# A change to a kernel

A Trainium2 kernel in raw Bass. Each change is traced through the code before it is run; then its result is given, and at the end why.

## The inputs

From the reference program:

~~~python
D_MODEL = 1024
BATCH = 1
SEQ = 256
DEPTH = 2
MEM_LEN = 256
BRANCH_WIDTH = D_MODEL // 2
N_BRANCH = 4
RWKV_HEAD_DIM = 64
RWKV_HEADS = BRANCH_WIDTH // RWKV_HEAD_DIM
RWKV_LORA = 64
RWKV_GN_EPS = 64e-5
MLA_NOPE = 64
MLA_ROPE = 32
MLA_V = 64
MLA_HEADS = BRANCH_WIDTH // MLA_V
MLA_Q_LORA = 3 * D_MODEL // 8
MLA_KV_LORA = D_MODEL // 4
ROPE_THETA = 10000.0
Q_BLOCK = 128
CONV_KERNEL = 31
XATTN_HEADS = 4
XATTN_HEAD_DIM = BRANCH_WIDTH // XATTN_HEADS
DEEPNORM_ALPHA = (2.0 * DEPTH) ** 0.25
DEEPNORM_BETA = (8.0 * DEPTH) ** -0.25
LN_EPS = 1e-5
RMS_EPS = 1e-6
MASK_VALUE = -1e30
RWKV_SHIFT_COLS = 3 * BRANCH_WIDTH + 2 * RWKV_LORA
SPLIT_SIZES = (
    RWKV_SHIFT_COLS, BRANCH_WIDTH,
    MLA_Q_LORA, MLA_KV_LORA, MLA_ROPE, BRANCH_WIDTH,
    2 * BRANCH_WIDTH, BRANCH_WIDTH,
    BRANCH_WIDTH, BRANCH_WIDTH,
    N_BRANCH * D_MODEL,
)
SPLIT_POINTS = tuple(int(s) for s in np.cumsum(SPLIT_SIZES)[:-1])
IN_COLS = int(sum(SPLIT_SIZES))
CTX_LEN = 256
def setup_inputs(seed=0):
    out = dict(first_inputs(seed))
    for name, value in second_inputs(seed + 1).items():
        if name != "x":
            out[name + "_2"] = value
    return out
def setup_inputs(seed=0):
    import zlib
    import numpy as np
    out = dict(_drawn_inputs(seed))
    spreads = {}
    factors = {'mem': 6.805,
     'b_gate': 8.0,
     'rwkv_w2': 8.0,
     'rwkv_a0': 8.0,
     'rwkv_a2': 2.935,
     'rwkv_k_k': 8.0,
     'rwkv_k_a': 8.0,
     'rwkv_lnx_g': 8.0,
     'rwkv_lnx_b': 8.0,
     'mla_q_norm': 8.0,
     'mla_w_uq': 4.362,
     'mla_kv_norm': 8.0,
     'mla_w_ukv': 3.08,
     'conv_b': 8.0,
     'conv_ln_g': 8.0,
     'conv_ln_b': 8.0,
     'xattn_w_mem_kv': 6.552,
     'b_mod_2': 2.957,
     'g_pre_2': 8.0,
     'g_post_2': 8.0,
     'na_rpb_2': 8.0,
     'swa_sink_2': 8.0}
    for name, (base, spread) in spreads.items():
        noise = np.random.default_rng([zlib.crc32(name.encode()), seed]).standard_normal(out[name].shape)
        drawn = base * np.exp(spread * noise) if base else spread * noise
        out[name] = __import__('jax').numpy.asarray(drawn.astype(out[name].dtype))
    for name, factor in factors.items():
        out[name] = (out[name] * factor).astype(out[name].dtype)
    return out
~~~

## The kernel

This version passes the check below. Parts that the changes do not touch are left out, as marked.

~~~python
import math
from contextlib import ExitStack
import numpy as np
import concourse.bass as bass
from concourse import mybir
F32 = mybir.dt.float32
F32R = mybir.dt.float32r
I32 = mybir.dt.int32
ALU = mybir.AluOpType
ACT = mybir.ActivationFunctionType
AX = mybir.AxisListType
P = 128
D = 1024
KD = D // P
T = 256
NT = T // P
DEPTH = 2
W = 512
KW = W // P
# ... lines 20 to 29 left out
def feeds(*names):
    for name in names:
        PANEL[name] = len(PANEL)
def turn(bank, *names):
    for name in names:
        USE[name] = (bank, TURNS[bank])
        TURNS[bank] += 1
def stream_of_a_layer():
    def rows(w):
        feeds(*[("mod", 4 * w + n) for n in range(4)])
        for b in range(2):
# ... lines 41 to 98 stand in the diff
DECAY = math.exp(-0.5)
U_CV, U_CG, U_QL, U_KVL, U_PE, U_XQ = 0, 4, 8, 11, 13, 14
U_R, U_K, U_V, U_L = 18, 22, 26, 30
U_GR, U_GM, U_GC, U_GX = 32, 36, 40, 44
N_UNITS = 48
# ... lines 104 to 157 left out
def first_model(nc, io, x_tok, mod, out=None):
    with ExitStack() as ctx:
# ... lines 160 to 163 left out
        hT = sb("hT", [P, N_UNITS, T])
# ... lines 165 to 170 left out
        brT = sb("brT", [P, 4 * KW, T])
# ... lines 172 to 177 left out
        ext = sb("ext", [P, 15, T])
# ... lines 179 to 183 left out
        bank = ctx.enter_context(nc.psum_tensor("m1_bank", [P, 8, 512], F32))
# ... lines 185 to 190 left out
        def v(name, i=0, rows=slice(0, P)):
            return vec[rows, VEC1[name] + i:VEC1[name] + i + 1]
        def A(i):
            return bank[:, 2 + i, :]
        ident = c("ident")
        eps6, eps5, eps_gn, eps_ln = (small[:, n:n + 1] for n in range(180, 184))
        ln_rows = hT[:, 20:28, :].rearrange("p u t -> p (u t)")
        mrow = ext[:, 10:14, :].rearrange("p k t -> p (k t)")
# ... lines 199 to 202 left out
        lat_sq, lat_n = ext[:, 0:5, :], ext[:, 5:10, :]
        lat_std, lat_var, lat_tmp = hT[:, 4:6, :], hT[:, 6:8, :], ext[:, 0:2, :]
# ... lines 205 to 208 left out
        conv_sq = hT[:, U_CV:U_CV + 4, :]
        pm, sw, sa = units(0, 13), units(13, 4), units(17, 4)
        cum, Pi, Pn, Pp = units(21, 4), units(25, 4), units(29, 4), units(33, 4)
        kk, k2, rsq = units(37, 4), units(41, 4), units(45, 4)
        AR = wk(49, 16).rearrange("p (g i s t) -> p g i s t", g=4, i=2, s=4)
        Bf, Kf = units(65, 4), units(69, 4)
        Btm = hT[:, 14:18, :].rearrange("p u t -> p (u t)").rearrange("p (i c) -> p i c", c=W)
        Ktm = hT[:, 18:22, :].rearrange("p u t -> p (u t)").rearrange("p (i c) -> p i c", c=W)
        Vtm = hT[:, 22:26, :].rearrange("p u t -> p (u t)").rearrange("p (i c) -> p i c", c=W)
        bv = hT[:, 26:30, :]
        S = hT[:, 30:32, :].rearrange("p n (g v) -> p n g v", g=4)
        X = hT[:, 36:44, :].rearrange("p u t -> p (u t)").rearrange("p (i h s c) -> p i h s c", i=NT, h=HEADS, s=2)
# ... lines 221 to 225 left out
        UX = wk(32, 4).rearrange("p (s h c) -> p s h c", s=2, h=HEADS)
        UA, UV = wk(32, 2), wk(34, 2)
        MT = wk(36, 4).rearrange("p (c g k) -> p c g k", c=2, g=4)
        Y = hT[:, 44:48, :].rearrange("p u t -> p (u t)").rearrange("p (i c) -> p i c", c=W)
# ... lines 230 to 236 stand in the diff
            "xT_ps xT_sb xT_split high_in split_in branches_read mem_in conv_h conv_pad conv_sg conv_acc mean_ps cen_in csq_in var_ps "
            "cstd_in cnorm conv_act conv_done lat_sq_in lat_ps lat_std lat_n_in q_ps k_ps v_ps q_sb rope_in v_sb kpe_in "
            "sc_ps sm_in exp_in p_in pt_ps pt_sb o_ps o_done ang_in trig_in mixed tanh_in wa_ps wa_in "
            "kk_in ksq_in knorm_ps knorm_in rwkv_f tm_ps tm_in rk_in bonus_ps prod_ps prod_in pow_ps0 pow_ps1 pow_dve0 pow_dve1 pow_act0 pow_act1 "
# ... lines 241 to 276 left out
        def _(pe):
# ... lines 278 to 280 left out
            with pe.Fori(0, DEPTH) as l:
# ... lines 282 to 289 left out
                def mod_rows(w):
                    for v in range(2 * w, 2 * w + 2):
                        for half in range(2):
                            wt = panel(("mod", 2 * v + half)).rearrange("p (k c) -> p k c", c=512)
                            if half == 0:
                                out = free(("row", v))
                            for k in range(4):
                                last = mm(out[32 * k:32 * k + 32, :], cact[:, 4 * half + k, :], wt[:, k, :],
                                          start=(half == 0), stop=(half == 1))
                            last.then_inc(s["panel_used"], 1)
                def mod_columns(w):
                    for v in range(2 * w, 2 * w + 2):
                        b, k = USE[("row", v)]
                        pe.wait_ge(bank_free[b], l * TURNS[b] + k + 2)
                    out = free(("col", w))
                    for u in range(8):
                        last = mm(out[:, 2 * u:2 * u + 2], mrow[:, u * P:(u + 1) * P], c("sum4", 2), start=True, stop=True)
                    last.then_inc(s["mcol_ps"], 1)
                def gate(q, p):
                    w = panel(("gate", q, p)).rearrange("p (u k c) -> p u k c", u=2, k=KD)
                    out = free(("gate", q, p))
                    for u in range(2):
                        for k in range(KD):
                            last = mm(out[:, u * T:(u + 1) * T], w[:, u, k, :], xF[:, k, :], start=(k == 0), stop=(k == KD - 1))
                    last.then_inc(s["panel_used"], 1)
                def branch(q):
                    w = panel(("branch", q)).rearrange("p (u k c) -> p u k c", u=4, k=KW)
                    for u in range(4):
                        if u % 2 == 0:
                            out = free(("branch", q, u // 2))
                        for k in range(KW):
                            last = mm(out[:, (u % 2) * T:(u % 2 + 1) * T], w[:, u, k, :], brT[:, (q // 2) * 4 + k, :],
                                      start=(k == 0), stop=(k == KW - 1))
                    last.then_inc(s["panel_used"], 1)
# ... lines 324 to 364 left out
                for n in range(24):
# ... lines 366 to 376 left out
                            last = mm(A(0)[:, 0:T], c("ones"), conv[:, k, :], start=(k == 0), stop=(k == KW - 1))
                        last.then_inc(s["mean_ps"], 1)
                    if n == 21:
                        pe.wait_ge(s["csq_in"], l + 1)
# ... lines 381 to 391 stand in the diff
                        for b in range(24)]
                w_uk = w29[:, 1024:2048].rearrange("p (k h c) -> p k h c", k=2, h=HEADS)
                for h in range(HEADS):
                    if h == 2:
# ... lines 396 to 401 left out
                    elif h == 6:
                        last.then_inc(s["panel_used"], 1)
                for h in range(HEADS):
                    if h == 4:
                        pe.wait_ge(s["q_sb"], 2 * l + 1)
                        pe.wait_ge(s["rope_in"], 2 * l + 1)
                    out = A((5, 0, 1, 2)[h // 2])[0:64, (h % 2) * T:(h % 2 + 1) * T]
                    for k in range(2):
# ... lines 410 to 416 stand in the diff
                panel(("lat", 3))
                for i in range(NT):
                    for k in range(2):
                        last = mm(A(3 + i), lat_n[:, 3 + k, i * P:(i + 1) * P], w[:, k * W:(k + 1) * W],
# ... lines 421 to 424 left out
                for a in range(4):
# ... lines 426 to 431 left out
                    for h in range(nh):
                        out = A(h // 2)[:, (h % 2) * T:(h % 2 + 1) * T]
                        if a < 2:
                            last = mm(out, qf[0:96, h, i * P:(i + 1) * P], kf[0:96, h, :], start=True, stop=True)
                        else:
# ... lines 437 to 459 stand in the diff
                    for h in range(nh):
                        for kt in range(2):
                            if a < 2:
                                last = mm(A(4)[(h % 2) * 64:(h % 2 + 1) * 64, (h // 2) * P:(h // 2 + 1) * P],
                                          vm[:, kt, h * 64:(h + 1) * 64], probT[:, 2 * h + kt, :],
                                          start=(kt == 0), stop=(kt == 1))
                            else:
# ... lines 467 to 476 stand in the diff
                    rows = slice(half * 64, half * 64 + 64)
                    for k in range(KW):
# ... lines 479 to 501 stand in the diff
                        pe.wait_ge(s["tm_in"], 4 * l + 1)
                    for i in range(NT):
                        for k in range(KW):
                            last = transpose(A((2 * n) % 4 + i)[:, k * P:(k + 1) * P], src[:, k, i * P:(i + 1) * P])
# ... lines 506 to 508 left out
                for k in range(KW):
                    last = mm(A(4 + k // 2)[:, (k % 2) * T:(k % 2 + 1) * T], c("head_ones"), rsq[:, k, :],
# ... lines 511 to 526 left out
                for i in range(NT):
# ... lines 528 to 531 left out
                    for g in range(4):
# ... lines 533 to 535 left out
                        rhs = AR[:, g, i, :, :].rearrange("p s t -> p (s t)")
                        mm(A(b), Bf[:, g, i * P:(i + 1) * P], rhs, start=True, stop=True)
                        mm(A(b + 1), Kf[:, g, i * P:(i + 1) * P], rhs, start=True, stop=True)
                        for par in range(2):
# ... lines 540 to 549 stand in the diff
                        heads4(q, ND, NTD, 3 * q + 1).then_inc(pow_ps[q], 1)
                    for h in range(HEADS):
                        last = mm(A(5)[:, h * 64:(h + 1) * 64], MKT[:, h, :], Vtm[:, i, h * 64:(h + 1) * 64],
                                  start=True, stop=True)
# ... lines 554 to 581 left out
                    for q in range(2):
                        pe.wait_ge(pow_dve[q], k * dve_n[q] + 8)
                        for h in range(4 * q, 4 * q + 4):
                            last = mm(A(3 * q)[:, (h % 4) * P:(h % 4 + 1) * P], U[:, h, :],
# ... lines 586 to 594 stand in the diff
                    for g in range(4):
                        for ch in chunks:
                            rows = slice(64 * ch, 64 * ch + 64)
                            last = mm(A(1 + ch)[:, g * P:(g + 1) * P], UA[rows, g * P:(g + 1) * P],
                                      Btm[rows, i, g * P:(g + 1) * P], start=True, stop=True)
# ... lines 600 to 605 left out
                    for ch in chunks:
                        rows = slice(64 * ch, 64 * ch + 64)
                        for h in range(HEADS):
                            at = slice(h * 64, (h + 1) * 64)
                            out_ = A(4 + ch)[64 * (h % 2):64 * (h % 2) + 64, (h // 2) * 64:(h // 2 + 1) * 64]
                            mm(out_, Btm[rows, i, at], UV[rows, at], start=h < 2, stop=False, skip_group_check=True)
                            mm(out_, Ktm[rows, i, at], Vtm[rows, i, at], start=False, stop=False, skip_group_check=True)
                    for h in range(HEADS):
# ... lines 614 to 620 stand in the diff
                        rows = slice(64 * ch, 64 * ch + 64)
                        pe.wait_ge(s["st_in"], 4 * l + n1 + 1)
                        if n1 < 3:
                            for g in range(4):
# ... lines 625 to 627 left out
                               start=False, stop=True, skip_group_check=True).then_inc(s["st_ps"], 1)
                        if ch == 0:
                            pe.wait_ge(s["zt_in"], k + 1)
                        for h in range(HEADS):
# ... lines 632 to 639 stand in the diff
                        last = transpose(A(4 + k // 2)[:, (k % 2) * T + i * P:(k % 2) * T + (i + 1) * P],
                                         Y[:, i, k * P:(k + 1) * P])
                last.then_inc(s["yt_ps"], 1)
                gate(1, 1)
                pe.wait_ge(s["rw_done"], l + 1)
                branch(0)
                branch(1)
# ... lines 647 to 657 left out
        def _(act):
# ... lines 659 to 665 left out
            a_(cact[:, :, 0:2], cin[:, :, :], ACT.Silu).then_inc(s["c_act"], 1)
            with act.Fori(0, DEPTH) as l:
                def used(name):
                    act.wait_ge(s["panel_used"], l * PANELS1 + PANEL[name] + 1)
                def mod_rows(w):
                    for v in range(2 * w, 2 * w + 2):
                        used(("mod", 2 * v + 1))
                        b = USE[("row", v)][0]
                        a_(mrow[:, (v % 2) * 512:(v % 2 + 1) * 512], bank[:, b, :], ACT.Copy).then_inc(bank_free[b], 1)
                def mod_columns(w):
                    act.wait_ge(s["mcol_ps"], l * PAIRS + w + 1)
                    b = USE[("col", w)][0]
                    a_(mod[:, bass.ds(l * 144 + 16 * w, 16)], bank[:, b, 0:16], ACT.Copy).then_inc(bank_free[b], 1)
                def gate(q, p):
                    t = MERGE_ORDER.index(q)
                    if p == 0 and t >= 2:
                        act.wait_ge(s["merged"], 8 * l + t - 1)
                    used(("gate", q, p))
                    for u in range(2):
                        at = q * 4 + p * 2 + u
                        last = a_(sgate(t)[:, 2 * p + u, :], bank[:, p, u * T:(u + 1) * T], ACT.Tanh,
                                  bias=half_b[:, at:at + 1], scale=0.5)
                    last.then_inc(bank_free[p], 1)
                    if p == 1:
                        act.drain()
                        act.sem_inc(s["sig_in"], 1)
# ... lines 692 to 713 left out
                for n in range(24):
# ... lines 715 to 717 left out
                    a_(hT[:, 2 * n:2 * n + 2, :], bank[:, n % 2, :].rearrange("p (u t) -> p u t", t=T),
                       ACT.Copy if n < 16 else ACT.Silu).then_inc(bank_free[n % 2], 1)
                    if 2 * n + 2 == U_CG + 4:
                        act.drain()
                        a_(hT[:, U_CG:U_CG + 4, :], hT[:, U_CG:U_CG + 4, :], ACT.Sigmoid).then_inc(s["conv_sg"], 1)
                    if n == 6:
                        act.drain()
                        a_(lat_sq, hT[:, U_QL:U_QL + 5, :], ACT.Square).then_inc(s["lat_sq_in"], 1)
# ... lines 726 to 730 left out
                        last.then_inc(s["lat_std"], 1)
                    if n == 20:
                        act.wait_ge(s["cen_in"], l + 1)
                        a_(conv_sq, conv, ACT.Square).then_inc(s["csq_in"], 1)
# ... lines 735 to 747 stand in the diff
                last.then_inc(s["conv_act"], 1)
                for n in range(2):
                    act.wait_ge(s["q_ps"], 2 * l + n + 1)
# ... lines 751 to 753 left out
                    last.then_inc(s["q_sb"], 1)
                for n in range(2):
                    act.wait_ge(s["k_ps"], 2 * l + n + 1)
# ... lines 757 to 763 stand in the diff
                last.then_inc(s["v_sb"], 1)
# ... lines 765 to 772 stand in the diff
                        last = a_(prob[:, h * T:(h + 1) * T], src, ACT.Exp, bias=small[:, h:h + 1], scale=sc,
                                  accum_out=small[:, 8 + h:9 + h])
                    last.then_inc(s["exp_in"], 1)
                    if a == 0:
# ... lines 777 to 797 stand in the diff
                for k in range(KW):
                    last = a_(sa[:, k, :], A(2 + k // 2)[:, (k % 2) * T:(k % 2 + 1) * T], ACT.Sigmoid, bias=v("a0", k))
# ... lines 800 to 818 stand in the diff
                        last = a_(dst[:, i, :], A((2 * n) % 4 + i), ACT.Copy)
                    last.then_inc(s["tm_in"], 1)
                act.wait_ge(s["tm_ps"], 4 * l + 4)
                for par in range(2):
                    last = a_(X[:, :, par::2, 0, :], A(2 + par).rearrange("p (i g c) -> p i g c", i=NT, g=4), ACT.Copy)
                last.then_inc(s["tm_in"], 1)
                def four(x):
                    return x.rearrange("p (h t) -> p h t", t=P)
                for i in range(NT):
                    k = 2 * l + i
                    hs = [slice(4 * q, 4 * q + 4) for q in range(2)]
# ... lines 830 to 836 stand in the diff
                        act.wait_ge(pow_ps[q], k * 9 + 2)
                        a_(mats(0, 2, 3)[:, :, hs[q], :], bank[:, 2 + 3 * q:4 + 3 * q, :].rearrange("p b (h t) -> p b h t", t=P),
                           ACT.Copy).then_inc(pow_act[q], 1)
                    for q in range(2):
# ... lines 841 to 863 stand in the diff
                              bias=v("lnx_b", k), scale=v("lnx_g", k))
                last.then_inc(s["yaff_in"], 1)
                gate(1, 1)
# ... lines 867 to 871 left out
        def _(dve):
# ... lines 873 to 906 left out
            with dve.Fori(0, DEPTH) as l:
# ... lines 908 to 913 left out
                def merge(q):
                    t = MERGE_ORDER.index(q)
                    u0 = 4 * (q % 2)
                    dve.wait_ge(s["sig_in"], 8 * l + t + 1)
                    dve.wait_ge(s["panel_used"], l * PANELS1 + PANEL[("branch", q)] + 1)
                    for j in range(2):
                        to = mg[:, u0 + 2 * j:u0 + 2 * j + 2, :] if t < 2 else sgate(t)[:, 2 * j:2 * j + 2, :]
                        V.scalar_tensor_tensor(to, sgate(t)[:, 2 * j:2 * j + 2, :], 1.0, bank[:, j, :].rearrange("p (u t) -> p u t", t=T),
                                               ALU.add, ALU.mult).then_inc(bank_free[j], 1)
                    dve.drain()
                    if t >= 2:
                        V.tensor_tensor(mg[:, u0:u0 + 4, :], mg[:, u0:u0 + 4, :], sgate(t), ALU.add)
                        dve.drain()
                    dve.sem_inc(s["merged"], 1)
# ... lines 928 to 931 left out
                V.tensor_tensor(padded[:, :, CONV_K - 1:], hT[:, U_CV:U_CV + 4, :], hT[:, U_CG:U_CG + 4, :], ALU.mult)\
# ... lines 933 to 953 left out
                V.reciprocal(lat_std, lat_std)
                refine(dve, V, lat_std, lat_var, lat_tmp)
                for j in range(5):
                    g = v("q_norm", j) if j < 3 else v("kv_norm", j - 3)
                    last = V.scalar_tensor_tensor(lat_n[:, j, :], hT[:, U_QL + j, :], g, lat_std[:, j // 3, :],
# ... lines 959 to 967 left out
                V.reciprocal(padded[:, 1, 0:T], padded[:, 0, 0:T])
# ... lines 969 to 972 left out
                V.tensor_tensor(kpe_tmp[lo, 0, :], hT[hi, U_PE, :], sinb[hi, :], ALU.mult)
                V.tensor_tensor(kpe_tmp[lo, 1, :], hT[lo, U_PE, :], cosb[lo, :], ALU.mult)
# ... lines 975 to 991 left out
                V.tensor_tensor(brT[:, 8:12, :], conv, hT[:, U_GC:U_GC + 4, :], ALU.mult).then_inc(s["conv_done"], 1)
                for a in range(4):
# ... lines 994 to 1008 left out
                        V.tensor_scalar(small[:, 0:4], small[:, 0:4], 128 ** -0.5, None, ALU.mult).then_inc(s["sm_in"], 1)
                    dve.wait_ge(s["exp_in"], 4 * l + a + 1)
                    V.reciprocal(small[:, 16:16 + nh], small[:, 8:8 + nh])
# ... lines 1012 to 1019 stand in the diff
                                    hT[:, gu:gu + 4, i * P:(i + 1) * P], ALU.mult).then_inc(s["o_done"], 1)
                n13 = M_L + 1
                V.tensor_tensor(pm[:, :, 1:T], hT[:, U_R:U_R + n13, 0:T - 1], hT[:, U_R:U_R + n13, 1:T], ALU.subtract)
                V.tensor_scalar(pm[:, :, 0:1], hT[:, U_R:U_R + n13, 0:1], -1.0, None, ALU.mult)
                dve.drain()
                for u in [M_L] + list(range(M_L)):
                    last = V.scalar_tensor_tensor(pm[:, u, :], pm[:, u, :], v("mu", u), hT[:, U_R + u, :], ALU.mult, ALU.add)
# ... lines 1027 to 1029 left out
                for k in range(KW):
                    last = V.tensor_scalar(kk[:, k, :], pm[:, M_K + k, :], v("k_k", k), None, ALU.mult)
                last.then_inc(s["kk_in"], 1)
                V.memset(AR[0:64, :, :, 1, :], 0.0)
# ... lines 1034 to 1061 stand in the diff
                dve.drain()
                for n in range(EXP_TERMS - 2, 0, -1):
# ... lines 1064 to 1069 stand in the diff
                dve.drain()
                V.tensor_tensor(Pp, cum, Pn, ALU.subtract)
                dve.drain()
                for k in range(KW):
                    V.tensor_tensor_scan(Pi[:, k, :], Pn[:, k, :], Pp[:, k, :], 0.0, ALU.mult, ALU.add)
                dve.drain()
                V.tensor_copy(Pp[:, :, 1:T], Pi[:, :, 0:T - 1])
                V.reciprocal(Pn, Pi)
# ... lines 1078 to 1080 left out
                V.tensor_tensor(Kf, k2, Pn, ALU.mult)
                V.tensor_tensor(Pn, sa, Pn, ALU.mult)
                dve.drain()
                V.tensor_tensor(Bf, kk, Pn, ALU.mult)
                for half in range(2):
                    rows = slice(64 * half, 64 * half + 64)
                    V.scalar_tensor_tensor(AR[rows, :, :, half, :].rearrange("p g i t -> p (g i) t"),
                                           kk[rows, :, :].rearrange("p g (i t) -> p (g i) t", t=P), -1.0,
                                           Pp[rows, :, :].rearrange("p g (i t) -> p (g i) t", t=P), ALU.mult, ALU.mult)
                    V.tensor_tensor(AR[rows, :, :, 2 + half, :].rearrange("p g i t -> p (g i) t"),
                                    pm[rows, M_R:M_R + 4, :].rearrange("p g (i t) -> p (g i) t", t=P),
                                    Pi[rows, :, :].rearrange("p g (i t) -> p (g i) t", t=P), ALU.mult)
                Pend = small[:, 96:112].rearrange("p (g c) -> p g c", g=4)
                V.tensor_copy(Pend, Pi[:, :, :].rearrange("p g (c t) -> p g c t", t=CHUNK)[:, :, :, CHUNK - 1])
                V.memset(S[:, 0, :, :], 0.0)
                dve.drain()
                dve.sem_inc(s["rwkv_f"], 1)
                for k in range(KW):
# ... lines 1099 to 1105 stand in the diff
                                    pm[:, M_V + 2 * j:M_V + 2 * j + 2, :], ALU.mult)
                dve.drain()
                dve.wait_ge(s["tm_in"], 4 * l + 3)
                dve.sem_inc(s["st_in"], 1)
                def four(x):
                    return x.rearrange("p (h t) -> p h t", t=P)
                for i in range(NT):
# ... lines 1113 to 1140 left out
                        for q in range(2):
                            dve.wait_ge(pow_ps[q], k * 9 + 5 + 2 * level)
                            V.tensor_copy(G[:, hs[q], :], four(A(3 * q + 1))).then_inc(pow_dve[q], 1)
                        add_u(6 + 2 * level)
# ... lines 1145 to 1151 stand in the diff
                    last.then_inc(s["mt_in"], 1)
                    dve.wait_ge(s["zt_ps"], k + 1)
                    for par in range(2):
                        rows = slice(64 * par, 64 * par + 64)
                        last = V.tensor_tensor(AR[rows, :, i, 2 + par, :], four(A(0)[rows, :]), AR[rows, :, i, 2 + par, :], ALU.add)
# ... lines 1157 to 1163 left out
                dve.wait_ge(s["y_in"], 2 * l + 2)
                Y3 = Y[:, :, :].rearrange("p i (h c) -> p (i h) c", c=64)
                V.tensor_reduce(small[:, 32:48], Y3, AX.X, ALU.add)
                dve.drain()
# ... lines 1168 to 1174 stand in the diff
                V.tensor_scalar(small[:, 136:152], small[:, 32:48], 1.0 / 64, 64e-5, ALU.mult, ALU.add)
                V.reciprocal(small[:, 48:64], small[:, 48:64])
                refine(dve, V, small[:, 48:64], small[:, 136:152], small[:, 152:168])
                V.tensor_tensor(Y3, Y3, small[:, 48:64].unsqueeze(2).broadcast_to([P, 16, 64]), ALU.mult).then_inc(s["yn_in"], 1)
                dve.wait_ge(s["yaff_in"], l + 1)
                V.tensor_tensor(brT[:, 0:4, :], brT[:, 0:4, :], bv, ALU.add)
                dve.drain()
                V.tensor_tensor(brT[:, 0:4, :], brT[:, 0:4, :], hT[:, U_GR:U_GR + 4, :], ALU.mult)
                dve.drain()
                dve.sem_inc(s["rw_done"], 1)
                for q in (0, 1):
                    merge(q)
# ... lines 1187 to 1205 left out
                V.reciprocal(small[:, 70:72], small[:, 70:72])
# ... lines 1207 to 1233 left out
def layout_first(inp):
# ... lines 1235 to 1237 left out
    rows = np.zeros((DEPTH, 2 * D), np.float32)
    splits = np.cumsum([1664, 512, 384, 256, 32, 512, 1024, 512, 512, 512])
    for l in range(DEPTH):
        rw, rg, ql, kvl, pe, mg, cu, cg, xq, xg, merge = np.split(inp["w_in"][l], splits, axis=1)
# ... lines 1242 to 1256 left out
        for n, panel in enumerate(np.concatenate([uq, uk], axis=1).reshape(P, 2, PAN).transpose(1, 0, 2)):
            place(("lat", n), panel)
        place(("lat", 2), rows_panels(ukv[:, :, 64:].reshape(256, 512), 2)[0])
# ... lines 1260 to 1262 left out
        mp = panels_of_units(blocks(merge), 2)
        for n in range(4):
            op = panels_of_units(blocks(inp["w_o_branch"][l, n]), 4)
            for h in range(2):
# ... lines 1267 to 1269 left out
                place(("branch", q), op[h])
# ... lines 1271 to 1280 left out
        rows[l] = np.concatenate([inp["ln_g"][l], inp["ln_b"][l]])
    c = np.stack([inp["c_2"][0], inp["c_ctx_2"]], axis=1).reshape(KD, P, 2).transpose(1, 0, 2).reshape(P, 2 * KD)
    return {"c": np.ascontiguousarray(c), "panels1": panels, "vec1": vec, "lora": lora, "ln_rows": rows, "con": constants(),
# ... lines 1284 to 1335 left out
def second_model(nc, io, x_tok, mod, out):
    with ExitStack() as ctx:
# ... lines 1338 to 1348 left out
        rows = sb("rows", [P, 2, D])
# ... lines 1350 to 1360 left out
        bank = ctx.enter_context(nc.psum_tensor("m2_bank", [P, 8, 512], F32))
# ... lines 1362 to 1688 left out
        def _(act):
            a_ = nc.scalar.activation
            def norm_in(e, l, sub, tiles):
# ... lines 1692 to 1700 left out
                for st in range(2):
                    for hf in range(2):
                        last = a_(rows[:, st, hf * 512:(hf + 1) * 512], bank[:, 4 + 2 * st + hf, :], ACT.Copy)
# ... lines 1704 to 1815 left out
        def _(dve):
# ... lines 1817 to 1835 left out
            def norm_in(e, l, sub, tiles):
# ... lines 1837 to 1840 left out
                for j in range(tiles // 2):
# ... lines 1842 to 1844 left out
                    V.reciprocal(r, r)
# ... lines 1846 to 1855 left out
            def norm_out(e, tiles):
                for j in range(tiles // 2):
# ... lines 1858 to 1860 left out
                    V.reciprocal(r, r)
                    refine(dve, V, r, small[:, 48:50], small[:, 52:54])
                    for i in range(2 * j, 2 * j + 2):
                        halves = lambda x: x.rearrange("p (h c) -> p h c", h=2)
                        V.scalar_tensor_tensor(bank[:, 2 * i:2 * i + 2, :], bank[:, 2 * i:2 * i + 2, :], small[:, 12 + i:13 + i],
                                               halves(rows[:, i // 2, :]), ALU.mult, ALU.mult)
# ... lines 1867 to 1919 left out
            for l in range(DEPTH):
# ... lines 1921 to 1984 left out
                for n in range(item, item + count):
# ... lines 1986 to 1997 left out
                    V.reciprocal(small[:, m + 8:m + 10], small[:, m + 4:m + 6])
# ... lines 1999 to 2063 left out
~~~

## The check

Each version is built for the chip and then run in the instruction-level simulator with its race detector on. The run must end, and the outputs must be finite and agree with the reference within bounds. A version can fail by a data race, a semaphore race, a deadlock, NaN or inf, wrong values, a read of memory that it has not written, or a refusal by the build. The simulator fills memory that was never written with NaN and refuses most reads of bytes that still belong to an earlier tile. The race detector takes semaphore waits and drains, with what follows from them, as order. Queue order serves between TensorE's matmuls and transposes, except in the row-tile case below; on another engine it does not order a compute instruction's write after an earlier compute instruction's read, whatever the distance. It also counts as data races, when nothing orders them, two engines on one PSUM bank and 32-partition quadrant, reads included; two matmuls from different row tiles of one tiling mode into one bank and quadrant; and two Pool instructions in which different Q7 cores both read or both write the same 16 partitions, the cores being counted from each operand's start partition. A wait on an engine's compute instruction covers its earlier compute instructions. Most reads of SBUF or PSUM bytes last written under another tensor's name are refused, padding included.

## Change 1, to the kernel above

~~~diff
--- before.py
+++ after.py
@@ -41,58 +41,58 @@
             turn(b, ("row", 2 * w + b))
     def columns_of(w):
         turn(w % 2, ("col", w))
-    def gates(q):
-        feeds(("gate", q, 0), ("gate", q, 1), ("branch", q))
-        for p in range(2):
-            turn(p, ("gate", q, p))
-        for b in range(2):
-            turn(b, ("branch", q, b))
     feeds(*[("mem", n) for n in range(4)])
     for n in range(4):
         turn(n % 2, ("mem", n))
     for n in range(24):
         feeds(("in", n))
         turn(n % 2, ("in", n))
-    rows(0)
-    columns_of(0)
-    feeds(("lat", 0), ("lat", 1))
-    rows(1)
-    feeds(("lat", 2), ("lat", 3))
-    columns_of(1)
-    gates(4)
-    gates(5)
-    for w in (2, 3):
-        rows(w)
-        columns_of(w)
+    feeds(*[("lat", n) for n in range(4)])
+    def gate(q, p):
+        feeds(("gate", q, p))
+        turn(p, ("gate", q, p))
+    def branch(q):
+        feeds(("branch", q))
+        for b in range(2):
+            turn(b, ("branch", q, b))
+    for a in range(2):
+        gate(4 + a, 0)
+        rows(a)
+        gate(4 + a, 1)
+        columns_of(a)
+        branch(4 + a)
+    rows(2)
+    gate(2, 0)
+    columns_of(2)
+    gate(2, 1)
+    rows(3)
+    columns_of(3)
+    branch(2)
+    gate(3, 0)
+    gate(3, 1)
+    branch(3)
     rows(4)
-    turn(0, ("gate", 2, 0))
+    gate(6, 0)
     columns_of(4)
-    turn(1, ("gate", 2, 1))
-    for b in range(2):
-        turn(b, ("branch", 2, b))
-    feeds(("gate", 2, 0), ("gate", 2, 1), ("branch", 2))
+    gate(6, 1)
     rows(5)
-    feeds(("gate", 3, 0))
-    turn(0, ("gate", 3, 0))
+    gate(7, 0)
     columns_of(5)
+    branch(6)
+    gate(7, 1)
     rows(6)
-    feeds(("gate", 3, 1), ("branch", 3))
-    turn(1, ("gate", 3, 1))
+    branch(7)
+    gate(0, 0)
     columns_of(6)
-    for b in range(2):
-        turn(b, ("branch", 3, b))
-    for w in (7, 8):
-        rows(w)
-        columns_of(w)
-    gates(6)
-    for q in (7, 0):
-        for p in range(2):
-            feeds(("gate", q, p))
-            turn(p, ("gate", q, p))
-    feeds(("branch", 7), ("gate", 1, 0), ("gate", 1, 1), ("branch", 0), ("branch", 1))
-    for name in (("branch", 7), ("gate", 1), ("branch", 0), ("branch", 1)):
-        for b in range(2):
-            turn(b, name + (b,))
+    rows(7)
+    columns_of(7)
+    gate(0, 1)
+    rows(8)
+    gate(1, 0)
+    columns_of(8)
+    gate(1, 1)
+    branch(0)
+    branch(1)
     feeds(*[("out", n) for n in range(4)])
 stream_of_a_layer()
 ALPHA = (2.0 * DEPTH) ** 0.25
@@ -230,7 +230,7 @@
         Ysq = hT[:, 40:44, :].rearrange("p u t -> p (u t)")
         mg = hT[:, 0:8, :]
         def sgate(t):
-            return hT[:, 8:12, :] if t % 2 == 0 else brT[:, 0:4, :] if t < 4 else hT[:, 36:40, :]
+            return hT[:, 8:12, :] if t % 2 == 0 else ext[:, 0:4, :]
         yln = hT[:, 12:20, :].rearrange("p u t -> p (u t)").rearrange("p (i c) -> p i c", c=D)
         s = {n: ctx.enter_context(nc.semaphore("m1_" + n)) for n in (
             "slot0 slot1 slot2 slot3 loaded c_in c_act mcol_ps vec_in half_in rows_in x_in out_st panel_used bank_free0 bank_free1 "
@@ -381,11 +381,8 @@
                         for k in range(KW):
                             last = mm(A(1)[:, 0:T], c("ones"), conv_sq[:, k, :], start=(k == 0), stop=(k == KW - 1))
                         last.then_inc(s["var_ps"], 1)
-                pe.wait_ge(s["c_act"], 1)
-                mod_rows(0)
                 pe.wait_ge(s["lat_n_in"], l + 1)
                 transpose_x(2)
-                mod_columns(0)
                 pe.wait_ge(s["cnorm"], l + 1)
                 w28, w29 = panel(("lat", 0)), panel(("lat", 1))
                 w_uq = [w28[:, b * P:(b + 1) * P] if b < 16 else w29[:, (b - 16) * P:(b - 15) * P]
@@ -410,7 +407,6 @@
                         last = mm(out, w_uk[:, k, h, :], lat_n[:, 3 + k, :], start=(k == 0), stop=(k == 1))
                     if h % 4 == 3:
                         last.then_inc(s["k_ps"], 1)
-                mod_rows(1)
                 w = panel(("lat", 2))
                 pe.wait_ge(s["q_sb"], 2 * l + 2)
                 pe.wait_ge(s["rope_in"], 2 * l + 2)
@@ -437,23 +433,27 @@
                             last = mm(out, hT[:, U_XQ + h, i * P:(i + 1) * P], kmT[:, h, :], start=True, stop=True)
                     last.then_inc(s["sc_ps"], 1)
                     if a == 0:
-                        mod_columns(1)
+                        pe.wait_ge(s["c_act"], 1)
                     if a < 2:
                         gate(4 + a, 0)
+                    mod_rows(a)
+                    if a < 2:
                         gate(4 + a, 1)
-                    else:
-                        mod_rows(a)
+                    elif a == 2:
+                        gate(2, 0)
                     pe.wait_ge(s["p_in"], 4 * l + a + 1)
                     for h in range(nh):
                         for kt in range(2):
                             last = transpose(A(h // 2)[:, ((h % 2) * 2 + kt) * P:((h % 2) * 2 + kt + 1) * P],
                                              prob[:, h * T + kt * P:h * T + (kt + 1) * P])
                     last.then_inc(s["pt_ps"], 1)
-                    if a < 2:
-                        pe.wait_ge(s["conv_done"], l + 1)
-                        branch(4 + a)
+                    mod_columns(a)
+                    if a == 2:
+                        gate(2, 1)
                     else:
-                        mod_columns(a)
+                        if a == 0:
+                            pe.wait_ge(s["conv_done"], l + 1)
+                        branch(2 if a == 3 else 4 + a)
                     pe.wait_ge(s["pt_sb"], 4 * l + a + 1)
                     if a:
                         pe.wait_ge(s["o_done"], 4 * l + a)
@@ -467,10 +467,7 @@
                                 last = mm(A(4)[:, h * P:(h + 1) * P], vmem[:, kt, h * P:(h + 1) * P],
                                           probT[:, 2 * h + kt, :], start=(kt == 0), stop=(kt == 1))
                     last.then_inc(s["o_ps"], 1)
-                mod_rows(4)
-                gate(2, 0)
-                mod_columns(4)
-                gate(2, 1)
+                gate(3, 0)
                 pe.wait_ge(s["tanh_in"], l + 1)
                 pe.wait_ge(s["vec_in"], 32 * (l + 1))
                 for half, rhs in ((0, rsq[0:64, 0, :]), (1, pm[64:128, M_L, :])):
@@ -479,23 +476,22 @@
                         last = mm(A(2 * half + k // 2)[:, (k % 2) * T:(k % 2 + 1) * T],
                                   lora[rows, k * P:(k + 1) * P], rhs, start=True, stop=True)
                 last.then_inc(s["wa_ps"], 1)
+                gate(3, 1)
                 pe.wait_ge(s["o_done"], 4 * l + 4)
-                branch(2)
                 pe.wait_ge(s["ksq_in"], l + 1)
                 for k in range(KW):
                     last = mm(A(4 + k // 2)[:, (k % 2) * T:(k % 2 + 1) * T], c("head_ones"), rsq[:, k, :],
                               start=True, stop=True)
                 last.then_inc(s["knorm_ps"], 1)
+                branch(3)
+                mod_rows(4)
+                gate(6, 0)
+                mod_columns(4)
+                gate(6, 1)
                 mod_rows(5)
-                gate(3, 0)
+                gate(7, 0)
                 mod_columns(5)
-                mod_rows(6)
-                gate(3, 1)
-                mod_columns(6)
-                branch(3)
-                for w in (7, 8):
-                    mod_rows(w)
-                    mod_columns(w)
+                branch(6)
                 pe.wait_ge(s["rwkv_f"], l + 1)
                 for n, src in enumerate((Bf, Kf, pm[:, M_V:M_V + 4, :])):
                     if n == 2:
@@ -540,10 +536,14 @@
                             last = mm(A(b + 2)[:, par * P:(par + 1) * P], AR[:, g, i, par, :],
                                       Bf[:, g, i * P:(i + 1) * P], start=True, stop=True)
                         last.then_inc(s["prod_ps"], 1)
-                        if g == 1:
-                            gate(6 + i, i)
+                        if g == 1 and i == 0:
+                            gate(7, 1)
+                        elif g == 1:
+                            mod_rows(7)
                         elif g == 3 and i == 0:
-                            gate(6, 1)
+                            mod_rows(6)
+                        elif g == 3:
+                            mod_columns(7)
                     pe.wait_ge(s["prod_in"], k * 4 + 4)
                     for q in range(2):
                         heads4(q, NTD, ND, 3 * q)
@@ -586,9 +586,9 @@
                                       X[:, i, h, :, :].rearrange("p s c -> p (s c)"), start=True, stop=True)
                         last.then_inc(pow_ps[q], 1)
                     if i == 0:
-                        branch(6)
+                        branch(7)
                     else:
-                        gate(0, 0)
+                        gate(0, 1)
                     pe.wait_ge(pow_act[0], k * act_n[0] + 6)
                     pe.wait_ge(pow_dve[1], k * dve_n[1] + 9)
                     chunks = range(2 if i == 0 else 1)
@@ -614,7 +614,8 @@
                         at = slice(h * 64, (h + 1) * 64)
                         mm(A(3)[:, at], QkT[:, h, :], Vtm[:, i, at], start=h == 0, stop=False, skip_group_check=True)
                         mm(A(3)[:, at], QbT[:, h, :], UV[:, at], start=False, stop=False, skip_group_check=True)
-                    gate(7 * (1 - i), i)
+                    if i == 0:
+                        gate(0, 0)
                     pe.wait_ge(s["mt_in"], k + 1)
                     for ch in range(2):
                         n1 = 2 * i + ch
@@ -632,8 +633,11 @@
                             last = mm(A(3)[rows, h * 64:(h + 1) * 64], AR[:, h // 2, i, 2 + h % 2, rows], S[:, n1 % 2, h // 2, :],
                                       start=False, stop=True, skip_group_check=True)
                     last.then_inc(s["y_ps"], 1)
-                branch(7)
+                    if i == 0:
+                        mod_columns(6)
+                mod_rows(8)
                 gate(1, 0)
+                mod_columns(8)
                 pe.wait_ge(s["yn_in"], l + 1)
                 for i in range(NT):
                     for k in range(KW):
@@ -735,13 +739,11 @@
                     if n == 22:
                         act.wait_ge(s["var_ps"], l + 1)
                         a_(padded[:, 0, 0:T], A(1)[:, 0:T], ACT.Sqrt, bias=eps5[:, :], scale=1.0 / W).then_inc(s["cstd_in"], 1)
-                mod_rows(0)
                 for n in range(4):
                     act.wait_ge(s["xT_ps"], 8 * l + 4 + n + 1)
                     i, q = n // 2, n % 2
                     a_(xF[:, 4 * q:4 * q + 4, i * P:(i + 1) * P],
                        A(2 + n).rearrange("p (k t) -> p k t", t=P), ACT.Copy).then_inc(s["xT_sb"], 1)
-                mod_columns(0)
                 act.wait_ge(s["cnorm"], l + 1)
                 for k in range(KW):
                     last = a_(conv[:, k, :], conv[:, k, :], ACT.Silu, bias=v("conv_ln_b", k), scale=v("conv_ln_g", k))
@@ -757,7 +759,6 @@
                     for j in range(2):
                         a_(kf[0:64, 4 * n + 2 * j:4 * n + 2 * j + 2, :],
                            A(((5, 0), (1, 2))[n][j])[0:64, :].rearrange("p (h t) -> p h t", t=T), ACT.Copy)
-                mod_rows(1)
                 used(("lat", 3))
                 for i in range(NT):
                     last = a_(vm[:, i, :], A(3 + i), ACT.Copy)
@@ -765,8 +766,6 @@
                 for a in range(4):
                     nh = 8 if a < 2 else 4
                     sc = 1.0 if a < 2 else 128 ** -0.5
-                    if a == 0:
-                        mod_columns(1)
                     act.wait_ge(s["sm_in"], 4 * l + a + 1)
                     for h in range(nh):
                         src = prob[:, h * T:(h + 1) * T] if a < 2 else A(h // 2)[:, (h % 2) * T:(h % 2 + 1) * T]
@@ -777,21 +776,21 @@
                         act.wait_ge(s["half_in"], l + 1)
                     if a < 2:
                         gate(4 + a, 0)
+                    mod_rows(a)
+                    if a < 2:
                         gate(4 + a, 1)
-                    else:
-                        mod_rows(a)
+                    elif a == 2:
+                        gate(2, 0)
                     act.wait_ge(s["pt_ps"], 4 * l + a + 1)
                     for b in range(nh // 2):
                         last = a_(probT[:, 4 * b:4 * b + 4, :], A(b).rearrange("p (b q) -> p b q", q=P), ACT.Copy)
                     last.then_inc(s["pt_sb"], 1)
-                    if a >= 2:
-                        mod_columns(a)
-                mod_rows(4)
-                gate(2, 0)
-                mod_columns(4)
-                gate(2, 1)
+                    mod_columns(a)
+                    if a == 2:
+                        gate(2, 1)
                 act.wait_ge(s["mixed"], l + 1)
                 a_(rsq[0:64, 0, :], pm[0:64, M_L, :], ACT.Tanh).then_inc(s["tanh_in"], 1)
+                gate(3, 0)
                 act.wait_ge(s["wa_ps"], l + 1)
                 for k in range(KW):
                     a_(sw[:, k, :], A(k // 2)[:, (k % 2) * T:(k % 2 + 1) * T], ACT.Sigmoid, bias=v("w0", k))
@@ -800,19 +799,18 @@
                 last.then_inc(s["wa_in"], 1)
                 act.wait_ge(s["kk_in"], l + 1)
                 a_(rsq, kk, ACT.Square).then_inc(s["ksq_in"], 1)
+                gate(3, 1)
                 act.wait_ge(s["knorm_ps"], l + 1)
                 for j in range(2):
                     last = a_(rsq[:, 2 * j:2 * j + 2, :], A(4 + j).rearrange("p (u t) -> p u t", t=T), ACT.Sqrt)
                 last.then_inc(s["knorm_in"], 1)
+                mod_rows(4)
+                gate(6, 0)
+                mod_columns(4)
+                gate(6, 1)
                 mod_rows(5)
-                gate(3, 0)
+                gate(7, 0)
                 mod_columns(5)
-                mod_rows(6)
-                gate(3, 1)
-                mod_columns(6)
-                for w in (7, 8):
-                    mod_rows(w)
-                    mod_columns(w)
                 for n, dst in enumerate((Btm, Ktm, Vtm)):
                     act.wait_ge(s["tm_ps"], 4 * l + n + 1)
                     for i in range(NT):
@@ -830,7 +828,10 @@
                     for q in range(2):
                         act.wait_ge(pow_ps[q], k * 9 + 1)
                         a_(NT2[:, hs[q], :], four(A(3 * q + 1)), ACT.Copy).then_inc(pow_act[q], 1)
-                    gate(6 + i, i)
+                    if i == 0:
+                        gate(7, 1)
+                    else:
+                        mod_rows(7)
                     act.wait_ge(s["rv_ps"], k + 1)
                     a_(X[:, i, :, 1, :], A(5).rearrange("p (h c) -> p h c", c=64), ACT.Copy).then_inc(s["rv_in"], 1)
                     for q in range(2):
@@ -841,23 +842,27 @@
                         act.wait_ge(pow_ps[q], k * 9 + 3)
                         a_(N2[:, hs[q], :], four(A(3 * q)), ACT.Copy).then_inc(pow_act[q], 1)
                     if i == 0:
-                        gate(6, 1)
+                        mod_rows(6)
+                    else:
+                        mod_columns(7)
                     for level in range(2):
                         for q in range(2):
                             act.wait_ge(pow_ps[q], k * 9 + 5 + 2 * level)
                             a_(Tr[:, hs[q], :], four(A(3 * q)), ACT.Copy).then_inc(pow_act[q], 1)
                     act.wait_ge(pow_ps[0], k * 9 + 9)
                     a_(UX[:, :, 0:4, :], A(0).rearrange("p (h s c) -> p s h c", h=4, s=2), ACT.Copy).then_inc(pow_act[0], 1)
-                    if i:
-                        gate(0, 0)
-                    gate(7 * (1 - i), i)
+                    gate(0, i)
                     act.wait_ge(s["y_ps"], k + 1)
                     a_(Y[:, i, :], A(3), ACT.Copy).then_inc(s["y_in"], 1)
+                    if i == 0:
+                        mod_columns(6)
                 act.wait_ge(s["ystd_req"], 2 * l + 1)
                 a_(Ysq, Y[:, :, :].rearrange("p i c -> p (i c)"), ACT.Square).then_inc(s["ysq_in"], 1)
+                mod_rows(8)
                 act.wait_ge(s["ystd_req"], 2 * l + 2)
                 a_(small[:, 48:64], small[:, 32:48], ACT.Sqrt, bias=eps_gn[:, :], scale=1.0 / 64).then_inc(s["ystd_in"], 1)
                 gate(1, 0)
+                mod_columns(8)
                 act.wait_ge(s["yt_ps"], l + 1)
                 for k in range(KW):
                     last = a_(brT[:, k, :], A(4 + k // 2)[:, (k % 2) * T:(k % 2 + 1) * T], ACT.Identity,
@@ -1012,8 +1017,8 @@
                     dve.drain()
                     V.tensor_tensor(p3, p3, small[:, 16:16 + nh].unsqueeze(2).broadcast_to([P, nh, T]),
                                     ALU.mult).then_inc(s["p_in"], 1)
-                    if a < 2:
-                        merge(4 + a)
+                    if a != 2:
+                        merge(2 if a == 3 else 4 + a)
                     dve.wait_ge(s["o_ps"], 4 * l + a + 1)
                     b0, gu = (4, U_GM) if a < 2 else (12, U_GX)
                     V.tensor_tensor(brT[:, b0:b0 + 4, i * P:(i + 1) * P], A(4).rearrange("p (c q) -> p c q", q=P),
@@ -1034,28 +1039,11 @@
                 V.memset(AR[0:64, :, :, 3, :], 0.0)
                 V.memset(AR[64:128, :, :, 0, :], 0.0)
                 V.memset(AR[64:128, :, :, 2, :], 0.0)
-                merge(2)
                 dve.wait_ge(s["wa_in"], l + 1)
                 for k in range(KW):
                     V.tensor_scalar(k2[:, k, :], sa[:, k, :], 1.0, v("k_a", k), ALU.subtract, ALU.mult)
                 dve.drain()
                 V.scalar_tensor_tensor(k2, k2, 1.0, pm[:, M_K:M_K + 4, :], ALU.add, ALU.mult)
-                dve.wait_ge(s["knorm_in"], l + 1)
-                V.tensor_scalar(Pn, rsq, 1e-20, None, ALU.max)
-                dve.drain()
-                V.reciprocal(Pn, Pn)
-                dve.drain()
-                for j in range(2):
-                    V.tensor_tensor(Pn[:, 2 * j:2 * j + 2, :], A(4 + j).rearrange("p (u t) -> p u t", t=T),
-                                    Pn[:, 2 * j:2 * j + 2, :], ALU.mult)
-                dve.drain()
-                V.tensor_tensor(rsq, rsq, Pn, ALU.add)
-                dve.drain()
-                V.tensor_scalar(rsq, rsq, 0.5, 1e-12, ALU.mult, ALU.max)
-                dve.drain()
-                V.reciprocal(rsq, rsq)
-                dve.drain()
-                V.tensor_tensor(kk, kk, rsq, ALU.mult)
                 V.tensor_scalar(Pp, sw, 0.5, None, ALU.subtract)
                 dve.drain()
                 V.scalar_tensor_tensor(cum, Pp, EXP_COEF[-1], Pp, ALU.add, ALU.mult)
@@ -1064,6 +1052,24 @@
                     V.scalar_tensor_tensor(cum, cum, EXP_COEF[n], Pp, ALU.add, ALU.mult)
                     dve.drain()
                 V.tensor_scalar(cum, cum, EXP_COEF[0], EXP_TOP, ALU.add, ALU.mult)
+                dve.drain()
+                merge(3)
+                dve.wait_ge(s["knorm_in"], l + 1)
+                V.tensor_scalar(Pn, rsq, 1e-20, None, ALU.max)
+                dve.drain()
+                V.reciprocal(Pn, Pn)
+                dve.drain()
+                for j in range(2):
+                    V.tensor_tensor(Pn[:, 2 * j:2 * j + 2, :], A(4 + j).rearrange("p (u t) -> p u t", t=T),
+                                    Pn[:, 2 * j:2 * j + 2, :], ALU.mult)
+                dve.drain()
+                V.tensor_tensor(rsq, rsq, Pn, ALU.add)
+                dve.drain()
+                V.tensor_scalar(rsq, rsq, 0.5, 1e-12, ALU.mult, ALU.max)
+                dve.drain()
+                V.reciprocal(rsq, rsq)
+                dve.drain()
+                V.tensor_tensor(kk, kk, rsq, ALU.mult)
                 dve.drain()
                 V.tensor_tensor(Pn.rearrange("p g (c t) -> p (g c) t", t=CHUNK), cum.rearrange("p g (c t) -> p (g c) t", t=CHUNK),
                                 over_heads(c("scan", CHUNK), 16), ALU.mult)
@@ -1099,7 +1105,7 @@
                     V.scalar_tensor_tensor(rsq[:, k, :], pm[:, M_R + k, :], v("r_k", k), k2[:, k, :], ALU.mult, ALU.mult)
                 dve.drain()
                 dve.sem_inc(s["rk_in"], 1)
-                merge(3)
+                merge(6)
                 dve.wait_ge(s["bonus_ps"], l + 1)
                 for j in range(2):
                     V.tensor_tensor(bv[:, 2 * j:2 * j + 2, :], A(4 + j).rearrange("p (u t) -> p u t", t=T),
@@ -1145,7 +1151,7 @@
                     dve.wait_ge(pow_ps[1], k * 9 + 9)
                     V.tensor_copy(UX[:, :, 4:8, :], A(3).rearrange("p (h s c) -> p s h c", h=4, s=2)).then_inc(pow_dve[1], 1)
                     if i == 0:
-                        merge(6)
+                        merge(7)
                     dve.wait_ge(s["mt_ps"], k + 1)
                     for ch in range(2 if i == 0 else 1):
                         last = V.tensor_tensor(MT[:, ch, :, :], four(A(1 + ch)), over_heads(c("head_ones"), 4), ALU.mult)
@@ -1168,7 +1174,6 @@
                 V.tensor_scalar(small[:, 32:48], small[:, 32:48], 1.0 / 64, None, ALU.mult)
                 dve.drain()
                 V.tensor_tensor(Y3, Y3, small[:, 32:48].unsqueeze(2).broadcast_to([P, 16, 64]), ALU.subtract).then_inc(s["ystd_req"], 1)
-                merge(7)
                 dve.wait_ge(s["ysq_in"], l + 1)
                 V.tensor_reduce(small[:, 32:48], Ysq.rearrange("p (h c) -> p h c", c=64), AX.X, ALU.add).then_inc(s["ystd_req"], 1)
                 dve.wait_ge(s["ystd_in"], l + 1)
~~~

### Trace

1. Hunks in order.
 - Stream tables: the order of `feeds` and of `turn` on banks 0 and 1 is rewritten.
 - `sgate(t)` for odd t moves from `brT[:, 0:4]` / `hT[:, 36:40]` to `ext[:, 0:4]`.
 - PE: `mod_rows(0)`, `mod_columns(0)` and `mod_rows(1)` leave the latent part. The attention loop interleaves gates 4, 5 and 2 with rows and columns 0 to 3. `branch(2)` sits at a=3, and the gate 3, wa, knorm, branch 3, rows 4/5 and gates 6/7 sequence is new.
 - PE chunk loop: i=0 has `gate(7, 1)` at g=1, `mod_rows(6)` at g=3, then `branch(7)`, `gate(0, 0)`, `mod_columns(6)`. i=1 has `mod_rows(7)` at g=1, `mod_columns(7)` at g=3, then `gate(0, 1)`. `mod_rows(8)` and `mod_columns(8)` surround `gate(1, 0)`.
 - ACT: the matching copies and Tanh calls move.
 - DVE: merges move (2 at a=3, 3 after `cum`, 6 before bonus, 7 in i=0), and the knorm block goes behind the exponential polynomial.

2. Does PE consume panels in feed order? Feed after lat: gate(4,0), rows 0, gate(4,1), branch 4; the same for 5/1; rows 2, gate(2,0), gate(2,1), rows 3, branch 2, gate(3,0), gate(3,1), branch 3, rows 4, gate(6,0), gate(6,1), rows 5, gate(7,0), branch 6, gate(7,1), rows 6, branch 7, gate(0,0), rows 7, gate(0,1), rows 8, gate(1,0), gate(1,1), branches 0, 1. The PE code issues exactly this sequence, and the columns fall in the `turn` order too. The tables agree with PE.

3. Merge order is 4, 5, 2, 3, 6, 7, 0, 1 before and after, so t is 0..7 in that order. `MERGE_ORDER` itself is left out. `gate` with t≥2 waits `merged` ≥ 8l+t-1, the merge two back, which is the last reader of the same `sgate` buffer. For t=3, `gate(3, 0)` waits 8l+2, i.e. merge(5), issued at a=1. The reuse of `ext[:, 0:4]` among gates is closed by that wait.

4. `ext[:, 0:4]` against its other printed users: `lat_sq`, read by PE for `lat_ps`, and `lat_tmp`, used by DVE before `lat_n_in`. Gate(5) runs at a=1, after ACT waits `sm_in`, which DVE raises later. `mrow` is `ext[:, 10:14]` and `lat_n` is `ext[:, 5:10]`, both disjoint. Other names over `ext` may lie in left-out lines and are not judged.

5. Operands of the moved branches. `branch(2)` at a=3 reads `brT[:, 4:8]`, written by DVE for a=0 and 1. PE at a=2 has passed `pe.wait_ge(s["o_done"], 4 * l + a)` with value 4l+2, which covers them. `branch(3)` follows the 4l+4 wait, and `branch(6)` reads `brT[:, 12:16]`, covered too. `conv_done` is waited at a=0 and serves `branch(5)` as well.

6. Attention loop, banks. Bank 0 in a=0: gate(4,0), row 0, col 0, branch. Bank 1: row 1, gate(4,1), branch. ACT copies gate(4,0), rows 0, gate(4,1), then columns 0 after `pt_sb`. PE waits for `p_in` from DVE only after rows and gates, and none of ACT's copies there waits on something PE issues later. At a=3, col 3 on bank 1 is freed by ACT before `branch(2)` needs it, and merge(2) can finish since `gate(2, 1)` was copied at the end of a=2. This part progresses.

7. Middle part. `gate(7, 0)` waits `merged` ≥ 8l+4, which is merge(3). That needs `gate(3, 1)` copied (ACT, before `knorm_ps`) and `branch(3)` (PE, after knorm). DVE runs merge(3) before its `knorm_in` wait, and neither ACT nor PE needs DVE's knorm result before that. Merge(6) then precedes the bonus wait, with `branch(6)` issued before `rwkv_f`. No cycle here.

8. Chunk loop, i=0, l=0 (k=0). Bank 1 turns run: branch(6,1), gate(7,1), row 13, branch(7,1). Merge(6) frees branch(6,1), so PE can issue `gate(7, 1)` at g=1. At g=3 PE enters `mod_rows(6)`: v=12 takes bank 0, whose previous turn branch(6,0) is freed by merge(6). v=13 takes bank 1 through `free(("row", 13))`, which must see gate(7,1) freed.

9. How much does `free` wait for? Its body is left out. `mod_columns` waits `l * TURNS[b] + k + 2` for "row turn k has been copied", so the counter carries an offset of one and "previous turn freed" is k+1. A weaker wait would let PE write a bank that ACT still has to read, so the passing kernel needs that value.

10. Who frees gate(7,1)? ACT's `gate(7, 1)` with `last.then_inc(bank_free[p], 1)`. In ACT's order it stands after `act.wait_ge(pow_ps[q], k * 9 + 1)` for q=0 and 1. For k=0 that is `pow_ps` ≥ 1.

11. Who raises `pow_ps` to 1? ACT then copies `A(3 * q + 1)` to `NT2`; the producer is `heads4(q, ND, NTD, 3 * q + 1).then_inc(pow_ps[q], 1)`. On PE this comes after the whole g loop and after `pe.wait_ge(s["prod_in"], k * 4 + 4)`. PE is held inside the g loop at g=3, so it never issues it. ACT waits for PE, and PE waits for ACT's free of bank 1.

12. Could the old placement have had the same shape? Old i=0 used `gate(6, 0)` on bank 0 at g=1 and `gate(6, 1)` on bank 1 at g=3, and old i=1 only `gate(7, 1)`. Each bank was used once before `pow_ps`, and none had to be freed by the ACT code behind that wait. The change puts two turns of bank 1 there.

13. The same shape appears at i=1: `mod_rows(7)` at g=1, and `mod_columns(7)` at g=3 waits that rows 14 and 15 are copied. ACT's `mod_rows(7)` also sits behind `pow_ps` ≥ k*9+1, with k=1 giving 10, raised only after the g loop. This is a second cycle, independent of how `free` is written, since the wait in `mod_columns` is printed.

14. Remaining places: the knorm block keeps its drains and its `knorm_in` wait, and `Pn` and `rsq` are not used by the polynomial, which runs on `Pp` and `cum`. `mod_rows(8)` on ACT follows `mod_columns(7)`, so `mrow` reuse is ordered by `mcol_ps`. Nothing there comes earlier than step 11.

15. Weighing: the cycle of steps 8 to 11 does not depend on timing and is met in layer 0, first chunk pair; step 13 confirms it with printed waits alone. A possible overlap of hidden `ext` users would be only conjecture. The forecast is that PE stops at row 13 in the product loop while ACT stands at its first `pow_ps` wait, and the run never ends.

Verdict before the run: it deadlocks (chance of passing: 4 in 100).

### Result

The version deadlocked.

~~~text
DeadlockException: Deadlock detected!
simulate(): machine quiescent with 26 timeline(s) still parked — deadlock:
  Core 0: PE waits for ACT, ACT waits for PE.
  The program has branches, so an instruction said to be still to come may never run.
  Core 0: PE is stuck at I-2583 (Matmult, kernel.py:297): m1_bank_free1 (Sem115) is 34 an
~~~

## Trying a fix

Step 10, with steps 8 and 11, found it. PE is parked in `mod_rows` (line 297) on bank 1; `m1_bank_free1` at 34 is the initial one plus 33 freed turns, so turn 33, `gate(7, 1)`, is uncopied before row 13. The cut message hides the target, likely 35. Step 13's `mod_rows(7)` needs the same move.

~~~diff
--- before.py
+++ after.py
@@ -826,11 +826,11 @@
                     k = 2 * l + i
                     hs = [slice(4 * q, 4 * q + 4) for q in range(2)]
-                    for q in range(2):
-                        act.wait_ge(pow_ps[q], k * 9 + 1)
-                        a_(NT2[:, hs[q], :], four(A(3 * q + 1)), ACT.Copy).then_inc(pow_act[q], 1)
                     if i == 0:
                         gate(7, 1)
                     else:
                         mod_rows(7)
+                    for q in range(2):
+                        act.wait_ge(pow_ps[q], k * 9 + 1)
+                        a_(NT2[:, hs[q], :], four(A(3 * q + 1)), ACT.Copy).then_inc(pow_act[q], 1)
                     act.wait_ge(s["rv_ps"], k + 1)
                     a_(X[:, i, :, 1, :], A(5).rearrange("p (h c) -> p h c", c=64), ACT.Copy).then_inc(s["rv_in"], 1)
~~~

ACT now frees `gate(7, 1)`, and in the second pass rows 14 and 15, before its first `pow_ps` wait. PE issues both at g=1, ahead of what it needs at g=3, so both cycles open. The `mrow` reuse stays behind ACT's `mod_columns(6)`, and no other counter changes its order. The remaining risk is a user of `ext[:, 0:4]` in left-out lines that the deadlock hid; later turns and merges recount without a cycle. Chance of passing: 83 in 100.

The patched version passed the check.

The pass confirms both moves together; `mod_rows(7)` was not tested alone, and the patched version was not run on a chip. The patch cures the fault and keeps the whole change. It gives up only ACT's freedom to copy `NT2` before the Tanh of `gate(7, 1)` or the row copies, work that PE issues earlier anyway.

## Why change 1 failed

A wait must not stand ahead of the only increment that its producer needs in order to satisfy it. The rule follows from the order of the two engines' code. Before the change, PE needed no free, inside the product loop, from ACT code behind the first `pow_ps` wait, so that wait could come first.

A chip would hang too; the Trainium skill's page on debugging hangs lists unsatisfiable semaphore waits as a cause.

The trace in hindsight. The forecast was right. Steps 8 to 11 decided it and hold. Step 9 rested on the left-out body of `free`; the reported count is one short of what step 9's offset gives for row 13, which fits its reading. Step 13 named a second cycle at i=1. The failing run never got there, and the patched version lacks it, since `mod_rows(7)` now precedes the wait. Step 4 left hidden users of `ext` open; the patched version keeps that buffer, so its pass meets that doubt as far as the simulator goes.

To carry over. When work that takes turns on a shared PSUM bank is moved into another engine's wait sequence, list for each second turn which engine frees the first, and check that no wait ahead of that free is met only by instructions behind the second turn.
